# A change to a kernel

A Trainium2 kernel in raw Bass. Each change is traced through the code before it is run; then its result is given, and at the end why.

## The inputs

From the reference program:

~~~python
D_MODEL = 1024
BATCH = 1
SEQ = 512
DEPTH = 1
D_MIX = D_MODEL
D_A = D_MIX // 2
A_GROUPS = 4
A_DH = D_A // A_GROUPS
A_CHUNK = 128
D_B = D_MIX - D_A
B_HEADS = 8
B_DH = D_B // B_HEADS
B_BLOCK = 256
B_TOPK = 3
B_QCHUNK = 64
D_IN_PROJ = 2 * D_A + 3 * D_B
D_PLE = 256
N_GROUPS = 4
EXP_PER_GROUP = 8
N_EXPERTS = N_GROUPS * EXP_PER_GROUP
D_FF_EXP = 256
TOP_K_EXP = 2
MOE_TCHUNK = 2048
EPS = 1e-6
NEG = -1e30
kernel_name = "hymba_gmlp_moba_hiermoe_block"
_drawn_inputs = setup_inputs
def setup_inputs(seed: int = 0) -> dict:
    key = jax.random.key(seed)
    ks = jax.random.split(key, 24)
    f = jnp.float32
    nrm = lambda k, shape, s: jax.random.normal(k, shape, f) * s
    gain = lambda k, shape: 1.0 + 0.05 * jax.random.normal(k, shape, f)
    L = DEPTH
    return {
        "x": jax.random.normal(ks[0], (BATCH, SEQ, D_MODEL), f),
        "p": jax.random.normal(ks[1], (DEPTH, BATCH, SEQ, D_PLE), f),
        "g_mix": gain(ks[2], (L, D_MODEL)),
        "w_in": nrm(ks[3], (L, D_MODEL, D_IN_PROJ), D_MODEL ** -0.5),
        "g_v_a": gain(ks[4], (L, D_A)),
        "w_s": nrm(ks[5], (L, A_GROUPS, A_CHUNK, A_CHUNK), A_CHUNK ** -0.5),
        "b_s": 1.0 + 0.1 * jax.random.normal(ks[6], (L, A_GROUPS, A_CHUNK), f),
        "g_q": gain(ks[7], (L, B_DH)),
        "g_k": gain(ks[8], (L, B_DH)),
        "g_out_a": gain(ks[9], (L, D_A)),
        "g_out_b": gain(ks[10], (L, D_B)),
        "w_out": nrm(ks[11], (L, D_MIX, D_MODEL), D_MIX ** -0.5),
        "g_ffn": gain(ks[12], (L, D_MODEL)),
        "w_group": nrm(ks[13], (L, D_MODEL, N_GROUPS), D_MODEL ** -0.5),
        "w_expert": nrm(ks[14], (L, D_MODEL, N_EXPERTS), D_MODEL ** -0.5),
        "w_gate_e": nrm(ks[15], (L, N_EXPERTS, D_MODEL, D_FF_EXP), D_MODEL ** -0.5),
        "w_up_e": nrm(ks[16], (L, N_EXPERTS, D_MODEL, D_FF_EXP), D_MODEL ** -0.5),
        "w_down_e": nrm(ks[17], (L, N_EXPERTS, D_FF_EXP, D_MODEL), D_FF_EXP ** -0.5),
        "g_ple": gain(ks[18], (L, D_MODEL)),
        "w_ple": nrm(ks[19], (L, D_PLE, D_MODEL), D_PLE ** -0.5),
        "w_ple_gate": nrm(ks[20], (L, D_MODEL, D_MODEL), D_MODEL ** -0.5),
    }
def setup_inputs(seed=0):
    import zlib
    import numpy as np
    out = dict(_drawn_inputs(seed))
    spreads = {}
    factors = {'g_ple': 8.0}
    for name, (base, spread) in spreads.items():
        noise = np.random.default_rng([zlib.crc32(name.encode()), seed]).standard_normal(out[name].shape)
        drawn = base * np.exp(spread * noise) if base else spread * noise
        out[name] = __import__('jax').numpy.asarray(drawn.astype(out[name].dtype))
    for name, factor in factors.items():
        out[name] = (out[name] * factor).astype(out[name].dtype)
    return out
~~~

## The kernel

This version passes the check below. Parts that the changes do not touch are left out, as marked.

~~~python
import concourse.bass as bass
from concourse import mybir
from contextlib import ExitStack
F32 = mybir.dt.float32
BF16 = mybir.dt.bfloat16
F32R = mybir.dt.float32r
I32 = mybir.dt.int32
U32 = mybir.dt.uint32
ALU = mybir.AluOpType
ACT = mybir.ActivationFunctionType
AX = mybir.AxisListType
P = 128
S = 512
D = 1024
NT = S // P
KD = D // P
DA = 512
GA = 4
H, DH = 8, 64
E, FF = 32, 256
NG, EPG = 4, 8
BLK = 64
RING = 6
NPAIR = E // 2
PAIRS = 2 * S
NR = NPAIR + (PAIRS - 1) // BLK + 1
N_SMALL = 13
EPS = 1e-6
NEG = -1e30
BIG = 3e38
SBUF_AT = 16640
MAGIC = float(0x5F3759DF)
def hybrid_layer(nc, x, p, g_mix, w_in, g_v_a, w_s, b_s, g_q, g_k, g_out_a, g_out_b, w_out, g_ffn,
# ... lines 34 to 44 left out
    hn_dram = nc.dram_tensor("hn_rows", [S, D], F32, kind="Internal").ap()
    y_dram = nc.dram_tensor("y_rows", [PAIRS, D], F32, kind="Internal").ap()
    y_v = y_dram.rearrange("(k t p) d -> t p k d", k=2, p=P)
    ctx = ExitStack()
    with ctx:
        place = [SBUF_AT]
        def sb(name, shape, dt=F32):
            at, n = place[0], 2 if dt is BF16 else 4
            for d in shape[1:]:
                n *= d
            place[0] = at + (n + 31) // 32 * 32
            return nc.alloc_sbuf_tensor_at(name, shape, dt, offset=at)
        def sem(name):
            return ctx.enter_context(nc.semaphore(name))
# ... lines 59 to 61 left out
        def fp22(name, first, n):
            return nc.alloc_sbuf_tensor_at(name, [P, n], F32R, offset=mem_at + 4 * first)
# ... lines 64 to 67 left out
        def tiles(tensor):
            return tensor[:, :].rearrange("p (k t) -> p k t", k=8)
        def chunk_pair(tensor):
            return tensor[:, :].rearrange("p (b k n) -> p b k n", b=2, k=KD)
# ... lines 72 to 81 left out
        a2 = mem[:, 24576:36864]
        work = mem[:, 36864:]
        u_a, v_a, q_b, k_b = (a1[:, 4096 + 2048 * c:6144 + 2048 * c].rearrange("p (t n) -> p t n", t=NT)
                              for c in range(4))
        ysq = a1[:, 6144:8192].rearrange("p (j t) -> p j t", j=4)
        kT = a2[:, 8192:10240].rearrange("p (j t) -> p j t", j=4)
        v_b = a2[:, 10240:12288].rearrange("p (t n) -> p t n", t=NT)
        wple = a2[:, 8192:10240].rearrange("p (k n) -> p k n", k=2)
        chunks = (u_a, v_a, q_b, k_b, v_b)
        qTz = work[:, 0:4096].rearrange("p (h t) -> p h t", h=H)
        hnT = work[:, 0:4096].rearrange("p (k t) -> p k t", k=KD)
        pW = work[:, 0:4096].rearrange("p (t n) -> p t n", t=NT)
        p_sb = work[:, 4096:5120].rearrange("p (t n) -> p t n", t=NT)
        probs = work[:, 4096:6144].rearrange("p (i k) -> p i k", i=NT)
        PT = work[:, 6144:8704].rearrange("p (b c q) -> p b c q", b=2, c=10)
        xs = work[:, 6144:8192].rearrange("p (b d) -> p b d", b=2)
        junk = work[:, 5120:6144]
        sqs = work[:, 4096:4608]
        wsT = work[:, 4608:5120].rearrange("p (g t) -> p g t", g=GA)
        wsb = work[:, 8192:8704].rearrange("p (g s) -> p g s", g=GA)
        xg = work[:, 4096:5120]
        xgT = work[:, 5120:6144].rearrange("p (k s) -> p k s", k=KD)
        ysb = work[:, 6144:7168]
        sil = work[:, 8192:8448].rearrange("p (b f) -> p b f", b=2)
        act = work[:, 8448:8704].rearrange("p (b f) -> p b f", b=2)
        aT = work[:, 8704:8960].rearrange("p (b f) -> p b f", b=2)
        yg = [a2[:, b * 2048:(b + 1) * 2048].rearrange("p (k d) -> p k d", k=2) for b in range(2)]
        hpT = a2[:, 4096:6144].rearrange("p (b k t) -> p b k t", b=2, k=KD)
        sg = a2[:, 6144:7168].rearrange("p (b n) -> p b n", b=2)
        gva = sb("gva", [P, DA])
        pT = sb("pT", [P, 2, S])
        ident = sb("ident", [P, P])
        causal = sb("causal", [P, P])
        earlier = sb("earlier", [P, P], BF16)
        ones_b = sb("ones_b", [P, P], BF16)
        ones1 = sb("ones1", [P, 1])
        g3 = sb("g3", [P, 3, KD])
        gqk = sb("gqk", [P, 2])
        goab = sb("goab", [P, 8])
        bs = sb("bs", [P, GA])
        wr = sb("wr", [P, KD, NG + E])
        ss3 = sb("ss3", [P, 3, NT])
        rs = sb("rs", [P, 3, NT])
        ssn = sb("ssn", [P, 3, 32])
        rsn = sb("rsn", [P, 3, 32])
        ssab = sb("ssab", [P, 2, NT])
        rsab = sb("rsab", [P, 2, NT])
        rt = sb("rt", [P, 32])
        nmx = sb("nmx", [P, H * NT])
        rsum = sb("rsum", [P, H * NT])
        rrec = sb("rrec", [P, H * NT])
        scratch = work[:, 5120:8960]
        used = [0]
        def tmp(*shape, rows=P, dt=F32):
            n, at = 1, used[0]
            for d in shape:
                n *= d
            used[0] += n
            assert used[0] <= 3840
            v = scratch[0:rows, at:at + n]
            if dt is not F32:
                v = v.bitcast(dt)
            names = "abc"[:len(shape)]
            return v.rearrange(f"p ({' '.join(names)}) -> p {' '.join(names)}", **dict(zip(names, shape)))
# ... lines 146 to 161 left out
        nr = tmp(NPAIR)
        incl = tmp(NPAIR)
        base = tmp(NPAIR)
        z0 = tmp(E)
        Ri = tmp(NT, E, dt=I32)
        Fi = tmp(NT, E, dt=I32)
        posf = tmp(2, NT)
        posi = tmp(2, NT, dt=I32)
        rndi = tmp(2, NT, dt=I32)
        rowf = tmp(2 * NT)
        rndf = tmp(2 * NT)
        ohs = tmp(2 * NT, P)
        ohb = tmp(2 * NT, NR)
        tbl = tmp(NR)
        tb2 = tmp(NR)
        regf = tmp(4 * NPAIR + 1)
        Mb = sb("Mb", [P, NT, E], BF16)
        cw = sb("cw", [P, 2, NT])
        gidx = sb("gidx", [P, NR], U32)
        sidx = sb("sidx", [P, NR], U32)
        gcol = sb("gcol", [P, 1], U32)
        scol = sb("scol", [P, 1], U32)
        regs = sb("regs", [P, 4 * NPAIR + 1], I32)
        rowv = sb("rowv", [P, 2, NT])
        n64 = sb("n64", [P, EPG])
        odd64 = sb("odd64", [P, NPAIR, 2])
        first = sb("first", [P, EPG])
        slf = sb("slf", [P, P])
        ps = [ctx.enter_context(nc.psum_tensor(f"ps{i}", [P, 512], F32)) for i in range(8)]
        ld_x = [sem(f"ld_x{t}") for t in range(NT)]
        ld_gain = sem("ld_gain")
# ... lines 193 to 199 left out
        ld_wpg = [sem(f"ld_wpg{b}") for b in range(2)]
        ld_xg = sem("ld_xg")
        ld_yg = [sem(f"ld_yg{b}") for b in range(2)]
        st_hn = [sem(f"st_hn{b}") for b in range(2)]
# ... lines 204 to 214 left out
        ws_done = sem("ws_done")
        ws_ready = sem("ws_ready")
        proj_done = sem("proj_done")
        proj_ev = sem("proj_ev")
        qk_ready = sem("qk_ready")
        v_ready = sem("v_ready")
        gq_ready = sem("gq_ready")
        kt_done = sem("kt_done")
# ... lines 223 to 226 left out
        mix_done = sem("mix_done")
        ya_ready = sem("ya_ready")
        sa_done = sem("sa_done")
# ... lines 230 to 233 left out
        nmx_ready = sem("nmx_ready")
        exp_done = sem("exp_done")
# ... lines 236 to 260 left out
        idx_ready = sem("idx_ready")
# ... lines 262 to 286 left out
        ORDER = [2, 3, 1, 4, 0]
        OUT_ORDER = [4, 5, 6, 7, 0, 1, 2, 3]
        block = ctx.enter_context(nc.Block())
        @block.sync
        def _(sp):
            def load_gate(slot, gate):
                sp.dma_start(slots[slot][:, 0], gate).then_inc(ld_gu[slot], 16)
            def load_up(slot, up):
                sp.dma_start(slots[slot][:, 1], up).then_inc(ld_gu[slot], 16)
            def load_down(slot, down):
                for c in range(2):
                    sp.dma_start(slots[slot][:, 2, c * D:c * D + D], down[:, c]).then_inc(ld_down[slot], 16)
            def load_static(e):
                load_gate(e % RING, gate_v[e])
                load_up(e % RING, up_v[e])
                load_down(e % RING, down_v[e])
# ... lines 303 to 336 left out
            for dst, src in small:
                sp.dma_start(dst, src, allow_slow_non_contiguous=True).then_inc(ld_small, 16)
            for n in range(2, 5):
                sp.wait_ge(proj_done, NT * (n - 1))
# ... lines 341 to 354 left out
            def store_rows(t):
                sp.wait_ge(xs_ready[1], t + 1)
                sp.dma_start(hn_dram[t * P:t * P + P], xs[:, t % 2]).then_inc(st_hn[t % 2], 16)
# ... lines 358 to 367 left out
            load_gate(5, gate_v[5])
            sp.wait_ge(ld_xg, 16)
            sp.wait_ge(pw_done, 2 * NT)
            load_up(5, up_v[5])
            sp.wait_ge(idx_ready, 1)
            with sp.Fori(0, 4) as i:
                for pair in range(3):
# ... lines 375 to 379 left out
            sp.dma_start(wpg[:, :, 0:512], wpg_kn[:, :, 0:512]).then_inc(ld_wpg[0], 16)
            rounds = sp.value_load(regs[0:1, 4 * NPAIR:4 * NPAIR + 1], min_val=NPAIR, max_val=NR - 1)
            sp.wait_ge(st_y, 16 * rounds)
            for t in range(NT):
# ... lines 384 to 393 left out
        def _(pool):
            steps = [0]
            def link(ins):
                steps[0] += 1
                ins.then_inc(pool_step, 1)
                pool.wait_ge(pool_step, steps[0])
# ... lines 400 to 408 left out
            for dst, pattern, first_value, mult in ((rowv, [[S, 2], [P, NT]], 1, 1), (n64, [[BLK, EPG]], 0, 0),
                                                    (odd64, [[0, NPAIR], [BLK, 2]], 0, 0),
                                                    (first, [[-1, EPG]], EPG, 0), (slf, [[1, P]], 0, 0)):
                link(pool.iota(dst[:], pattern=pattern, base=first_value, channel_multiplier=mult,
                               allow_small_or_imprecise_dtypes=True))
            pool.memset(ones1[:, :], 1.0).then_inc(consts, 1)
            pool.wait_ge(ws_ready, 1)
            pool.affine_select(out=wsT, in_=wsT, compare_op=ALU.is_ge, fill=0.0, base=0,
                               pattern=[[0, GA], [1, P]], channel_multiplier=-1).then_inc(ws_ready, 1)
            pool.wait_ge(ws_ready, 2)
            pool.memset(qTz[64:128].rearrange("p (j b) t -> p j b t", b=2)[:, :, 0], 0.0).then_inc(qz_zero, 1)
            pool.wait_ge(qz_zero, 1)
            pool.memset(qTz[0:64].rearrange("p (j b) t -> p j b t", b=2)[:, :, 1], 0.0).then_inc(qz_zero, 1)
            for n, k in enumerate(OUT_ORDER):
                pool.wait_ge(wohi_ready, n + 1)
                pool.tensor_tensor(wout_lo[:, k], wout[:, k], wout_hi[:, k], ALU.subtract).then_inc(wolo_ready, 1)
            pool.wait_ge(idx_ready, 1)
            for b in range(2):
                pool.wait_ge(st_hn[b], 32)
            rounds = pool.value_load(regs[0:1, 4 * NPAIR:4 * NPAIR + 1], min_val=NPAIR, max_val=NR - 1)
            pool.indirect_dma_start(out=xg, out_offset=None, in_=hn_dram,
                                    in_offset=bass.IndirectOffsetOnAxis(ap=gidx[:, 0:1], axis=0)).then_inc(ld_xg, 16)
            pool.wait_ge(xgt_done, 2)
            pool.indirect_dma_start(out=xg, out_offset=None, in_=hn_dram,
                                    in_offset=bass.IndirectOffsetOnAxis(ap=gidx[:, 1:2], axis=0)).then_inc(ld_xg, 16)
            def gather(r):
                pool.wait_ge(xgt_done, 2 * r)
                pool.tensor_copy(gcol[:, :], gidx[:, bass.ds(r, 1)]).then_inc(column_ready, 1)
                pool.wait_ge(column_ready, 1)
                pool.sem_clear(column_ready)
                pool.indirect_dma_start(out=xg, out_offset=None, in_=hn_dram,
                                        in_offset=bass.IndirectOffsetOnAxis(ap=gcol[:, :], axis=0))\
                    .then_inc(ld_xg, 16)
            def scatter(r):
                pool.wait_ge(ysb_ready, 2 * r + 4)
                pool.tensor_copy(scol[:, :], sidx[:, bass.ds(r, 1)]).then_inc(column_ready, 1)
                pool.wait_ge(column_ready, 1)
                pool.sem_clear(column_ready)
                pool.indirect_dma_start(out=y_dram, out_offset=bass.IndirectOffsetOnAxis(ap=scol[:, :], axis=0),
                                        in_=ysb, in_offset=None, bounds_check=PAIRS - 1, oob_is_err=False)\
                    .then_inc(st_y, 16)
            with pool.Fori(0, rounds - 1) as r:
                gather(r + 2)
                scatter(r)
            scatter(rounds - 1)
        @block.tensor
        def _(pe):
            mm = nc.tensor.matmul
            def transposes_of_tile(k, t, bank=None):
                pe.wait_ge(xs_ready[k], t + 1)
                back = 2 if k == 0 else 1
                if t >= back:
                    pe.wait_ge(nT_ready[k], t - back + 1)
                rows = xs[:, t % 2].rearrange("p (a k) -> p k a", k=KD)
                bank = 2 * (t % 2) if k == 0 else 4
                for j in range(KD):
                    last = nc.tensor.transpose(ps[bank + j // 4][:, j % 4 * P:j % 4 * P + P], rows[:, j], ident[:, :])
                last.then_inc(xt_done[k], 1)
            pe.wait_ge(consts, 1)
            def project(n, t):
# ... lines 469 to 472 left out
                if m >= 2:
                    pe.wait_ge(proj_ev, m - 1)
                for k in range(KD):
                    if t == 0 and k % 2 == 0:
                        pe.wait_ge(whi_ready, 4 * n + k // 2 + 1)
                        pe.wait_ge(wlo_ready, 4 * n + k // 2 + 1)
                    for a, b in ((x_hi, win_hi), (x_hi, win_lo), (x_lo, win_hi)):
                        last = mm(ps[4 + m % 2][:, :], a[:, k, t * P:t * P + P], b[:, n % 2, k],
                                  start=(k == 0 and a is x_hi and b is win_hi), stop=(k == KD - 1 and a is x_lo))
                last.then_inc(proj_done, 1)
# ... lines 483 to 487 left out
            pe.wait_ge(ld_small, 16 * N_SMALL)
            for g in range(GA):
                last = nc.tensor.transpose(ps[6][:, g * P:g * P + P], wsb[:, g], ident[:, :])
            last.then_inc(ws_done, 1)
            for n in range(1, 5):
                for t in range(NT):
                    project(n, t)
                    if n == 3:
                        pe.wait_ge(qk_ready, NT + t + 1)
                        if t >= 2:
                            pe.wait_ge(kt_ready, t - 1)
                        for j in range(4):
                            last = nc.tensor.transpose(ps[t % 2][:, j * P:j * P + P], k_b[:, t, j * P:j * P + P],
                                                       ident[:, :])
                        last.then_inc(kt_done, 1)
            pe.wait_ge(kt_ready, NT)
            pe.wait_ge(qz_zero, 2)
            for t in range(NT):
                for j in range(4):
                    last = nc.tensor.transpose(ps[t][:, j * P:j * P + P], q_b[:, t, j * P:j * P + P], ident[:, :])
                last.then_inc(qt_done, 1)
            pe.wait_ge(ws_ready, 2)
            pe.wait_ge(v_ready, NT)
            for g in range(GA):
                if g >= 2:
                    pe.wait_ge(ya_ready, g - 1)
                mm(ps[6 + g % 2][:, :], wsT[:, g], v_a[:, :, g * P:g * P + P], start=True, stop=True)\
                    .then_inc(mix_done, 1)
            def scores(hh, i):
                n = hh * NT + i
                if hh:
                    pe.wait_ge(exp_done, n - NT + 1)
                mm(ps[i][:, 0:(i + 1) * P], qTz[:, hh, i * P:i * P + P], kT[:, hh // 2, 0:(i + 1) * P],
                   start=True, stop=True).then_inc(s_done, 1)
            for b in range(2):
                pe.wait_ge(qt_ready[b], NT)
            pe.wait_ge(proj_ev, 5 * NT)
            for i in range(NT):
                scores(0, i)
            def values(hh):
                pe.wait_ge(pt_ready, NT * (hh + 1))
                if hh % 2 == 0:
                    if hh >= 4:
                        pe.wait_ge(yb_ready, hh // 2 - 1)
                        pe.wait_ge(ysq_ready, hh // 2 - 1)
                    else:
                        pe.wait_ge(ya_ready, GA)
                rows = slice(64 * (hh % 2), 64 * (hh % 2) + 64)
                for i in range(NT):
                    for kt in range(i + 1):
                        last = mm(ps[6 + hh // 2 % 2][rows, i * P:i * P + P], v_b[:, kt, hh * DH:hh * DH + DH],
                                  PT[:, hh % 2, i * (i + 1) // 2 + kt], start=(kt == 0), stop=(kt == i))
                last.then_inc(pv_done, 1)
            for hh in range(H):
                for i in range(NT):
# ... lines 543 to 555 left out
            for t in range(NT):
# ... lines 557 to 559 left out
                for j in range(4):
                    last = nc.tensor.transpose(ps[4 + t % 2][:, j * P:j * P + P], u_a[:, t, j * P:j * P + P], ident[:, :])
                last.then_inc(yat_done, 1)
                if t == 1:
                    values(H - 1)
            def squares_of_y_b():
                pe.wait_ge(ysq_ready, 4)
                for t in range(NT):
                    for j in range(4):
                        last = mm(ps[6][:, t:t + 1], ysq[:, j, t * P:t * P + P], ones1[:, :],
                                  start=(j == 0), stop=(j == 3))
                last.then_inc(sb_done, 1)
# ... lines 572 to 595 left out
            def transposes_of_p(t):
                if t == 0:
                    pe.wait_ge(ld_ple, 32)
                else:
                    pe.wait_ge(pp_ready, t)
                for k in range(2):
                    last = nc.tensor.transpose(ps[7][:, k * P:k * P + P], p_sb[:, t, k * P:k * P + P], ident[:, :])
                last.then_inc(pp_done, 1)
# ... lines 604 to 608 left out
            def embedding(t):
                pe.wait_ge(pp_ready, t + 1)
                for half in range(2):
                    n = 2 * t + half
                    if n >= 2:
                        pe.wait_ge(pw_ready, n - 1)
                    for k in range(2):
                        last = mm(ps[n % 2][:, :], pT[:, k, t * P:t * P + P], wple[:, k, half * 512:half * 512 + 512],
                                  start=(k == 0), stop=(k == 1))
                    last.then_inc(pw_done, 1)
# ... lines 619 to 646 left out
            embedding(3)
            pe.wait_ge(idx_ready, 1)
            def transpose_half(half, n):
                rows = xg.rearrange("p (a k) -> p k a", k=KD)
                pe.wait_ge(ld_xg, n)
                for k in range(4):
                    last = nc.tensor.transpose(ps[6 + half][:, k * P:k * P + P], rows[:, 4 * half + k], ident[:, :])
                last.then_inc(xgt_done, 1)
# ... lines 655 to 679 left out
            def pair_rounds(q, pair, loaded):
                rounds = pe.value_load(regs[0:1, bass.ds(q, 1)], min_val=1, max_val=S // BLK)
                before = pe.value_load(regs[0:1, bass.ds(q + NPAIR, 1)], min_val=0, max_val=2 * NR)
                with pe.Fori(0, rounds) as k:
                    expert_round(before + 2 * k, pair, loaded)
# ... lines 685 to 695 left out
            for t in range(NT):
                for half in range(2):
# ... lines 698 to 703 left out
                    for k in range(KD):
# ... lines 705 to 707 left out
                        for a, b in ((hp_hi, wpg_hi), (hp_hi, wpg_lo), (hp_lo, wpg_hi)):
                            last = mm(ps[n % 4][:, :], a[:, t % 2, k], b[:, k, half * 512:half * 512 + 512],
                                      start=(k == 0 and a is hp_hi and b is wpg_hi), stop=(k == KD - 1 and a is hp_lo))
                    last.then_inc(pg_done, 1)
# ... lines 712 to 714 left out
        def _(act_e):
            e_ = nc.scalar
            def squares(k, t):
                e_.activation(junk, h[:, t], ACT.Square, accum_out=ss3[:, k, t:t + 1]).then_inc(sq_done[k], 1)
                act_e.wait_ge(sq_done[k], t + 1)
            act_e.dma_start(g3[:, 0], g_mix[0].rearrange("(p k) -> p k", k=KD)).then_inc(ld_gain, 16)
# ... lines 721 to 723 left out
            def upper_weights(n):
                if n:
                    act_e.wait_ge(ld_win[n % 2], 16 * ((n + 1) // 2))
                if n >= 2:
                    act_e.wait_ge(proj_done, NT * (n - 1))
                for k in range(0, KD, 2):
                    if n == 0:
                        act_e.wait_ge(ld_win0[k // 2], 16)
                    e_.activation(win_hi[:, n % 2, k:k + 2], win[:, n % 2, k:k + 2], ACT.Copy).then_inc(whi_ready, 1)
            def upper_x(t):
                act_e.wait_ge(nT_ready[0], t + 1)
                e_.activation(x_hi[:, :, t * P:t * P + P], xnT[:, :, t * P:t * P + P], ACT.Copy).then_inc(xhi_ready, 1)
            upper_x(0)
            upper_weights(0)
            for n, c in enumerate(ORDER):
                for t in range(NT):
                    m = n * NT + t
                    if n == 0 and t + 1 < NT:
                        upper_x(t + 1)
                    if t == 2 and n + 1 < len(ORDER):
                        upper_weights(n + 1)
                    act_e.wait_ge(proj_done, m + 1)
                    e_.activation(chunks[c][:, t], ps[4 + m % 2][:, :], ACT.Gelu_apprx_tanh if c < 2 else ACT.Copy)\
                        .then_inc(proj_ev, 1)
            act_e.wait_ge(gq_ready, 1)
            for t in range(NT):
                act_e.wait_ge(qt_done, t + 1)
                e_.activation(qTz[64:128].rearrange("p (j b) t -> p j b t", b=2)[:, :, 1, t * P:t * P + P],
                              ps[t][64:128, :].rearrange("p (j t) -> p j t", j=4), ACT.Copy, scale=gqk[64:128, 0:1])\
                    .then_inc(qt_ready[1], 1)
            act_e.wait_ge(ya_ready, GA)
            for t in range(NT):
                e_.activation(junk[:, 0:DA], u_a[:, t], ACT.Square, accum_out=ssab[:, 0, t:t + 1]).then_inc(sa_done, 1)
                act_e.wait_ge(sa_done, t + 1)
            def exps(hh, i):
                n = hh * NT + i
                act_e.wait_ge(nmx_ready, n + 1)
                e_.activation(probs[:, i, 0:(i + 1) * P], ps[i][:, 0:(i + 1) * P], ACT.Exp, bias=nmx[:, n:n + 1],
                              accum_out=rsum[:, n:n + 1]).then_inc(exp_done, 1)
            def squares_of_rows(j):
                act_e.wait_ge(yb_ready, j + 1)
                e_.activation(ysq[:, j], ps[6 + j % 2][:, :], ACT.Square).then_inc(ysq_ready, 1)
            def upper_rows(j):
                act_e.wait_ge(yb_ready, j + 1)
                e_.activation(y_hi[:, 4 + j], yT[:, 4 + j], ACT.Copy).then_inc(ybhi_ready, 1)
            for i in range(NT - 1):
                exps(0, i)
            for hh in range(H):
                for i in range(NT):
                    n = hh * NT + i
                    act_e.wait_ge(pt_done, n + 1)
                    if hh >= 2:
                        act_e.wait_ge(pv_done, hh - 1)
                    e_.activation(PT[:, hh % 2, i * (i + 1) // 2:(i + 1) * (i + 2) // 2].rearrange("p a b -> p (a b)"),
                                  ps[4 + n % 2][:, 0:(i + 1) * P], ACT.Copy).then_inc(pt_ready, 1)
                    if n + NT - 1 < H * NT:
                        exps((n + NT - 1) // NT, (n + NT - 1) % NT)
                    if i == 1:
                        k = OUT_ORDER[hh]
                        act_e.wait_ge(ld_wout[k // 4], 16)
                        e_.activation(wout_hi[:, k], wout[:, k], ACT.Copy).then_inc(wohi_ready, 1)
                    if hh and hh % 2 == 0 and i == 3:
                        squares_of_rows(hh // 2 - 1)
                        upper_rows(hh // 2 - 1)
            for t in range(NT):
                act_e.wait_ge(yat_ready, t + 1)
                c = slice(t * P, t * P + P)
                e_.activation(y_hi[:, 0:4, c], yT[:, 0:4, c], ACT.Copy).then_inc(yahi_ready, 1)
                if t == 1:
                    upper_rows(H // 2 - 1)
            squares_of_rows(H // 2 - 1)
            for t in range(NT):
# ... lines 796 to 799 left out
                act_e.wait_ge(pp_done, t + 1)
                e_.activation(pT[:, :, t * P:t * P + P], ps[7][:, 0:2 * P].rearrange("p (k t) -> p k t", k=2), ACT.Copy)\
                    .then_inc(pp_ready, 1)
            act_e.wait_ge(lgt_done, 1)
            e_.activation(lgT[:, :], ps[6][0:NG + E, :], ACT.Copy).then_inc(lgt_ready, 1)
            act_e.wait_ge(ex_in, 1)
            e_.activation(lg[:, :, 0:NG], lg[:, :, 0:NG], ACT.Exp).then_inc(ex_out, 1)
            act_e.wait_ge(ex_in, 2)
            e_.activation(m12[:, 2], m12[:, 1], ACT.Exp).then_inc(ex_out, 1)
            for n in range(2 * NT):
                act_e.wait_ge(pw_done, n + 1)
                e_.activation(pW[:, n // 2, n % 2 * 512:n % 2 * 512 + 512], ps[n % 2][:, :], ACT.Copy)\
                    .then_inc(pw_ready, 1)
            act_e.wait_ge(idx_ready, 1)
            rounds = act_e.value_load(regs[0:1, 4 * NPAIR:4 * NPAIR + 1], min_val=NPAIR, max_val=NR - 1)
            act_e.sem_inc(ysb_ready, 2)
            def round_of_blocks(r, first):
                for s in range(2):
                    act_e.wait_ge(gu_done, 2 * r + (s + 3))
                    act_e.wait_ge(act_ready, 2 * r + (s + 1))
                    e_.activation(sil[:, s], ps[s][:, 0:P], ACT.Silu).then_inc(sil_ready, 1)
                for s in range(2):
                    act_e.wait_ge(block_done, 2 * r + (s + 3))
# ... lines 823 to 831 left out
            def sigmoids(t):
                for half in range(2):
                    n = 2 * t + half
                    act_e.wait_ge(pg_done, n + 1)
                    if n >= 2:
                        act_e.wait_ge(sg_used, n - 1)
                    e_.activation(sg[:, n % 2], ps[n % 4][:, :], ACT.Sigmoid).then_inc(sg_ready, 1)
            def upper_gate(half):
                act_e.wait_ge(ld_wpg[half], 16)
                c = slice(half * 512, half * 512 + 512)
                for k in range(0, KD, 2):
                    e_.activation(wpg_hi[:, k:k + 2, c], wpg[:, k:k + 2, c], ACT.Copy).then_inc(pghi_ready, 1)
            def squares_of_result(t):
                act_e.wait_ge(h2_ready, 2 * (t + 1))
                squares(2, t)
# ... lines 847 to 849 left out
            for t in range(NT):
                act_e.wait_ge(nT_ready[2], t + 1)
                if t >= 2:
                    act_e.wait_ge(pg_done, 2 * (t - 1))
                e_.activation(hp_hi[:, t % 2], hpT[:, t % 2], ACT.Copy).then_inc(hphi_ready, 1)
                if t == 0:
                    upper_gate(1)
# ... lines 857 to 862 left out
        def _(dve):
            v = nc.vector
            steps = [0]
            def link(ins):
                steps[0] += 1
                ins.then_inc(dve_step, 1)
                dve.wait_ge(dve_step, steps[0])
            def rsqrt(dst, m, n, width):
                t = rt[:, 0:width]
                link(v.tensor_scalar(m, m, 1.0 / n, EPS, ALU.mult, ALU.add))
                link(v.tensor_scalar(dst.bitcast(I32), m.bitcast(I32), 1, None, ALU.logical_shift_right))
                link(v.tensor_scalar(dst.bitcast(I32), dst.bitcast(I32), -1.0, MAGIC, ALU.mult, ALU.add))
                for _ in range(3):
                    link(v.tensor_tensor(t, dst, dst, ALU.mult))
                    link(v.scalar_tensor_tensor(out=t, in0=t, scalar=-0.5, in1=m, op0=ALU.mult, op1=ALU.mult))
                    link(v.scalar_tensor_tensor(out=dst, in0=t, scalar=1.5, in1=dst, op0=ALU.add, op1=ALU.mult))
            def scaled_rows(k, t):
                dve.wait_ge(sq_done[k], t + 1)
                rsqrt(rs[:, k, t:t + 1], ss3[:, k, t:t + 1], D, 1)
                if t >= 2:
                    dve.wait_ge(xt_done[k], t - 1)
                    if k == 1:
                        dve.wait_ge(st_hn[t % 2], 16)
                v.tensor_scalar(xs[:, t % 2], h[:, t], rs[:, k, t:t + 1], None, ALU.mult).then_inc(xs_ready[k], 1)
            def normed(k, t, dst):
                dve.wait_ge(xt_done[k], t + 1)
                bank = 2 * (t % 2) if k == 0 else 4
                for b in range(2):
                    ins = v.tensor_tensor(dst[:, 4 * b:4 * b + 4],
                                          ps[bank + b][:, :].rearrange("p (k t) -> p k t", k=4),
                                          g3[:, k, 4 * b:4 * b + 4].unsqueeze(2).broadcast_to([P, 4, P]), ALU.mult)
                ins.then_inc(nT_ready[k], 1)
            def lower_x(t):
                dve.wait_ge(xhi_ready, t + 1)
                c = slice(t * P, t * P + P)
                v.tensor_tensor(x_lo[:, :, c], xnT[:, :, c], x_hi[:, :, c], ALU.subtract).then_inc(xlo_ready, 1)
            def lower_weights(n):
                for k in range(0, KD, 2):
                    dve.wait_ge(whi_ready, 4 * n + k // 2 + 1)
                    v.tensor_tensor(win_lo[:, n % 2, k:k + 2], win[:, n % 2, k:k + 2], win_hi[:, n % 2, k:k + 2],
                                    ALU.subtract).then_inc(wlo_ready, 1)
# ... lines 904 to 915 left out
            dve.wait_ge(ws_done, 1)
            v.tensor_copy(wsT.rearrange("p g t -> p (g t)"), ps[6][:, :]).then_inc(ws_ready, 1)
            for n, c in enumerate(ORDER[0:3]):
                w = DH if n < 2 else P
                m = DA // w
                for t in range(NT):
                    dve.wait_ge(proj_ev, n * NT + t + 1)
                    link(v.tensor_tensor(sqs, chunks[c][:, t], chunks[c][:, t], ALU.mult))
                    link(v.tensor_reduce(ssn[:, n, t * m:t * m + m], sqs.rearrange("p (a b) -> p a b", b=w),
                                         axis=AX.X, op=ALU.add))
                    if t == 1 and n:
                        lower_weights(n + 1)
                rsqrt(rsn[:, n, 0:NT * m], ssn[:, n, 0:NT * m], w, NT * m)
                for t in range(NT):
# ... lines 930 to 933 left out
                    else:
                        link(ins)
                        v.tensor_tensor(v_a[:, t], v_a[:, t], gva[:, :], ALU.mult).then_inc(v_ready, 1)
            for t in range(NT):
                dve.wait_ge(kt_done, t + 1)
                v.tensor_scalar(kT[:, :, t * P:t * P + P], ps[t % 2][:, :].rearrange("p (j t) -> p j t", j=4),
                                gqk[:, 1:2], None, ALU.mult).then_inc(kt_ready, 1)
                if t == 1:
                    lower_weights(4)
            v.tensor_scalar(gqk[:, 0:1], gqk[:, 0:1], DH ** -0.5, None, ALU.mult).then_inc(gq_ready, 1)
            dve.wait_ge(gq_ready, 1)
            for t in range(NT):
                dve.wait_ge(qt_done, t + 1)
                v.tensor_scalar(qTz[0:64].rearrange("p (j b) t -> p j b t", b=2)[:, :, 0, t * P:t * P + P],
                                ps[t][0:64, :].rearrange("p (j t) -> p j t", j=4), gqk[0:64, 0:1], None, ALU.mult)\
                    .then_inc(qt_ready[0], 1)
            dve.wait_ge(proj_ev, 5 * NT)
            for g in range(GA):
                dve.wait_ge(mix_done, g + 1)
                u = u_a[:, :, g * P:g * P + P]
                v.scalar_tensor_tensor(out=u, in0=ps[6 + g % 2][:, :].rearrange("p (n d) -> p n d", n=NT),
                                       scalar=bs[:, g:g + 1], in1=u, op0=ALU.add, op1=ALU.mult).then_inc(ya_ready, 1)
            def row_max(hh, i):
                n = hh * NT + i
                dve.wait_ge(s_done, n + 1)
                diag = ps[i][:, i * P:i * P + P]
                link(v.tensor_tensor(diag, diag, causal[:, :], ALU.add))
                v.tensor_reduce(nmx[:, n:n + 1], ps[i][:, 0:(i + 1) * P], axis=AX.X, op=ALU.max, negate=True)\
                    .then_inc(nmx_ready, 1)
            for i in range(NT):
                row_max(0, i)
            dve.wait_ge(sa_done, NT)
            rsqrt(rsab[:, 0], ssab[:, 0], DA, NT)
            for t in range(NT):
                v.tensor_scalar(u_a[:, t], u_a[:, t], rsab[:, 0, t:t + 1], None, ALU.mult).then_inc(ya_scaled, 1)
            def scale_probs(n):
                dve.wait_ge(exp_done, n + 1)
                link(v.reciprocal(rrec[:, n:n + 1], rsum[:, n:n + 1]))
                cols = probs[:, n % NT, 0:(n % NT + 1) * P]
                v.tensor_scalar(cols, cols, rrec[:, n:n + 1], None, ALU.mult).then_inc(p_ready, 1)
            def y_b_rows(j):
                dve.wait_ge(pv_done, 2 * j + 2)
                v.tensor_scalar(yT[:, 4 + j], ps[6 + j % 2][:, :], goab[:, 4 + j:5 + j], None, ALU.mult)\
                    .then_inc(yb_ready, 1)
            def lower_rows(j):
                dve.wait_ge(ybhi_ready, j + 1)
                v.tensor_tensor(y_lo[:, 4 + j], yT[:, 4 + j], y_hi[:, 4 + j], ALU.subtract).then_inc(yblo_ready, 1)
# ... lines 981 to 992 left out
            def y_a_tile(t):
                dve.wait_ge(yat_done, t + 1)
                v.tensor_tensor(yT[:, 0:4, t * P:t * P + P], ps[4 + t % 2][:, :].rearrange("p (k t) -> p k t", k=4),
                                goab[:, 0:4].unsqueeze(2).broadcast_to([P, 4, P]), ALU.mult).then_inc(yat_ready, 1)
            def lower_tile(t):
                dve.wait_ge(yahi_ready, t + 1)
                c = slice(t * P, t * P + P)
                v.tensor_tensor(y_lo[:, 0:4, c], yT[:, 0:4, c], y_hi[:, 0:4, c], ALU.subtract).then_inc(yalo_ready, 1)
# ... lines 1001 to 1010 left out
            dve.wait_ge(sb_done, 1)
            v.tensor_copy(ssab[:, 1], ps[6][:, 0:NT]).then_inc(sb_read, 1)
            dve.wait_ge(sb_read, 1)
            rsqrt(rsab[:, 1], ssab[:, 1], DA, NT)
            for t in range(NT):
                for half in range(2):
# ... lines 1017 to 1020 left out
                    v.scalar_tensor_tensor(out=cols, in0=ps[2 * (n % 2) + 1][:, :], scalar=rsab[:, 1, t:t + 1], in1=cols,
                                           op0=ALU.mult, op1=ALU.add).then_inc(h_ready, 1)
                scaled_rows(1, t)
                if t:
# ... lines 1025 to 1030 left out
            def col(a):
                return a.unsqueeze(2)
            def one_hot_of_max(dst, src, top, n):
                link(v.tensor_reduce(top, src, axis=AX.X, op=ALU.max))
                link(v.tensor_tensor(dst, src, col(top).broadcast_to([P, NT, n]), ALU.is_equal))
                link(v.tensor_tensor(dst, dst, first[:, 0:n].unsqueeze(1).broadcast_to([P, NT, n]), ALU.mult))
                link(v.tensor_reduce(r4[:, :, 3], dst, axis=AX.X, op=ALU.max))
                link(v.tensor_tensor(dst, dst, col(r4[:, :, 3]).broadcast_to([P, NT, n]), ALU.is_equal))
# ... lines 1039 to 1051 left out
            for t in range(NT):
                for M, oh in ((M1, oh1), (M2, oh2)):
                    link(v.tensor_tensor(M[:, t].rearrange("p (g e) -> p g e", g=NG), oh_gb[:, t],
                                         oh[:, t:t + 1].broadcast_to([P, NG, EPG]), ALU.mult))
            v.tensor_tensor(Mb[:, :, :], M1[:, :, :], M2[:, :, :], ALU.add).then_inc(mb_ready, 1)
            dve.wait_ge(ex_out, 2)
            link(v.tensor_reduce(r4[:, :, 1], lg[:, :, 0:NG], axis=AX.X, op=ALU.add))
            link(v.tensor_scalar(m12[:, 3], m12[:, 2], 1.0, None, ALU.add))
            link(v.tensor_tensor(r4[:, :, 1], r4[:, :, 1], m12[:, 3], ALU.mult))
            link(v.reciprocal(cw[:, 0], r4[:, :, 1]))
# ... lines 1062 to 1066 left out
            link(v.tensor_tensor(cmp8[:, :, :], cnt[:, :].unsqueeze(2).broadcast_to([P, E, EPG]),
                                 n64[:, :].unsqueeze(1).broadcast_to([P, E, EPG]), ALU.is_gt))
            link(v.tensor_reduce(chunks_of[:, :], cmp8[:, :, :], axis=AX.X, op=ALU.add))
            link(v.tensor_reduce(nr[:, :], chunks_of[:, :].rearrange("p (q b) -> p q b", b=2), axis=AX.X, op=ALU.max))
            link(v.tensor_scalar(nr[:, :], nr[:, :], 1.0, None, ALU.max))
            link(v.tensor_tensor_scan(out=incl[:, :], data0=nr[:, :], data1=nr[:, :], initial=0.0,
                                      op0=ALU.add, op1=ALU.max))
            link(v.tensor_tensor(base[:, :], incl[:, :], nr[:, :], ALU.subtract))
            link(v.scalar_tensor_tensor(out=z0[:, :].rearrange("p (q b) -> p q b", b=2),
                                        in0=base[:, :].unsqueeze(2).broadcast_to([P, NPAIR, 2]), scalar=float(P),
                                        in1=odd64[:, :, :], op0=ALU.mult, op1=ALU.add))
            link(v.tensor_scalar(Fi[:, :, :], Ri[:, :, :], 6, None, ALU.logical_shift_right))
            link(v.tensor_scalar(Ri[:, :, :], Ri[:, :, :], BLK - 1, None, ALU.bitwise_and))
            link(v.scalar_tensor_tensor(out=r32[:, :, :], in0=Fi[:, :, :], scalar=float(P), in1=Ri[:, :, :],
                                        op0=ALU.mult, op1=ALU.add))
            link(v.tensor_tensor(r32[:, :, :], r32[:, :, :], z0[:, :].unsqueeze(1).broadcast_to([P, NT, E]), ALU.add))
            for k, M in ((0, M1), (1, M2)):
                link(v.tensor_tensor(s32[:, :, :], M[:, :, :], r32[:, :, :], ALU.mult))
                link(v.tensor_reduce(posf[:, k], s32[:, :, :], axis=AX.X, op=ALU.add))
            link(v.tensor_copy(posi[:, :, :], posf[:, :, :]))
            link(v.tensor_scalar(rndi[:, :, :], posi[:, :, :], 7, None, ALU.logical_shift_right))
            link(v.tensor_scalar(posi[:, :, :], posi[:, :, :], P - 1, None, ALU.bitwise_and))
            link(v.tensor_copy(rndf[:, :], rndi[:, :, :].rearrange("p k t -> p (k t)")))
            link(v.tensor_copy(rowf[:, :], posi[:, :, :].rearrange("p k t -> p (k t)")))
            link(v.tensor_tensor(ohb[:, :, :], slf[:, 0:NR].unsqueeze(1).broadcast_to([P, 2 * NT, NR]),
                                 rndf[:, :].unsqueeze(2).broadcast_to([P, 2 * NT, NR]), ALU.is_equal))
            link(v.tensor_tensor(ohb[:, :, :], ohb[:, :, :], rowv[:, :, :].rearrange("p k t -> p (k t)").unsqueeze(2)
                                 .broadcast_to([P, 2 * NT, NR]), ALU.mult))
            v.tensor_tensor(ohs[:, :, :], slf[:, :].unsqueeze(1).broadcast_to([P, 2 * NT, P]),
                            rowf[:, :].unsqueeze(2).broadcast_to([P, 2 * NT, P]), ALU.is_equal).then_inc(oh_ready, 1)
            link(v.tensor_copy(regf[:, 0:NPAIR], nr[:, :]))
            link(v.tensor_scalar(regf[:, NPAIR:2 * NPAIR], base[:, :], 2.0, None, ALU.mult))
            for n in range(2):
                link(v.tensor_scalar(regf[:, (2 + n) * NPAIR:(3 + n) * NPAIR], incl[:, :], 2.0, n + 1.0, ALU.mult,
                                     ALU.add))
            link(v.tensor_copy(regf[:, 4 * NPAIR:4 * NPAIR + 1], incl[:, NPAIR - 1:NPAIR]))
            link(v.tensor_copy(regs[:, :], regf[:, :]))
            dve.wait_ge(idx_done, 1)
            link(v.tensor_scalar(tbl[:, :], ps[6][:, 0:NR], -1.0, 0.0, ALU.add, ALU.max))
            link(v.tensor_scalar(tb2[:, :], ps[6][:, 0:NR], float(S), float(-S), ALU.is_gt, ALU.mult))
            link(v.tensor_tensor(gidx[:, :], tbl[:, :], tb2[:, :], ALU.add))
            link(v.tensor_scalar(tb2[:, :], ps[6][:, 0:NR], 0.0, float(4 * PAIRS), ALU.is_equal, ALU.mult))
            v.tensor_tensor(sidx[:, :], tbl[:, :], tb2[:, :], ALU.add).then_inc(idx_ready, 1)
            dve.wait_ge(idx_ready, 1)
            rounds = dve.value_load(regs[0:1, 4 * NPAIR:4 * NPAIR + 1], min_val=NPAIR, max_val=NR - 1)
            def xgt_copy(m, half):
                dve.wait_ge(xgt_done, m)
                v.tensor_tensor(xgT[:, 4 * half:4 * half + 4], ps[6 + half][:, :].rearrange("p (k s) -> p k s", k=4),
                                g3[:, 1, 4 * half:4 * half + 4].unsqueeze(2).broadcast_to([P, 4, P]), ALU.mult)\
                    .then_inc(xgt_ready, 1)
            for half in range(2):
                xgt_copy(half + 1, half)
            with dve.Fori(0, rounds) as r:
                for s in range(2):
                    dve.wait_ge(sil_ready, 2 * r + (s + 1))
                    dve.wait_ge(at_done, 2 * r + (s + 1))
                    v.tensor_tensor(act[:, s], sil[:, s], ps[s][:, P:2 * P], ALU.mult).then_inc(act_ready, 1)
                for s in range(2):
# ... lines 1125 to 1128 left out
            def combine(t):
                dve.wait_ge(ld_yg[t % 2], 16 * (t // 2 + 1))
                for k in range(2):
                    v.scalar_tensor_tensor(out=h[:, t], in0=yg[t % 2][:, k], scalar=cw[:, k, t:t + 1], in1=h[:, t],
                                           op0=ALU.mult, op1=ALU.add).then_inc(h2_ready, 1)
                    dve.wait_ge(h2_ready, 2 * t + k + 1)
            def finish(t):
                for half in range(2):
                    n = 2 * t + half
                    dve.wait_ge(sg_ready, n + 1)
                    c = slice(half * 512, half * 512 + 512)
                    v.tensor_tensor(pW[:, t, c], pW[:, t, c], sg[:, n % 2], ALU.mult).then_inc(sg_used, 1)
                    dve.wait_ge(sg_used, n + 1)
                    last = v.tensor_tensor(h[:, t, c], h[:, t, c], pW[:, t, c], ALU.add)
                    if half == 0:
                        link(last)
                last.then_inc(out_ready, 1)
            def lower_gate(half):
                c = slice(half * 512, half * 512 + 512)
                for k in range(0, KD, 2):
                    dve.wait_ge(pghi_ready, 4 * half + k // 2 + 1)
                    v.tensor_tensor(wpg_lo[:, k:k + 2, c], wpg[:, k:k + 2, c], wpg_hi[:, k:k + 2, c], ALU.subtract)\
                        .then_inc(pglo_ready, 1)
# ... lines 1152 to 1170 left out
_INS = ["x", "p", "g_mix", "w_in", "g_v_a", "w_s", "b_s", "g_q", "g_k", "g_out_a", "g_out_b", "w_out", "g_ffn",
        "w_group", "w_expert", "w_gate_e", "w_up_e", "w_down_e", "g_ple", "w_ple", "w_ple_gate"]
def kernel(**inputs):
# ... lines 1174 to 1178 left out
    for name in _INS:
        a = np.ascontiguousarray(inputs[name])
        arrays[f"in_{name}"] = a
        args.append(nc.dram_tensor(f"in_{name}", a.shape, mybir.dt.from_np(a.dtype), kind="ExternalInput").ap())
    out = nc.dram_tensor("out_h", (1, S, D), F32, kind="ExternalOutput").ap()
# ... lines 1184 to 1187 left out
~~~

## The check

Each version is built for the chip and then run in the instruction-level simulator with its race detector on. The run must end, and the outputs must be finite and agree with the reference within bounds. A version can fail by a data race, a semaphore race, a deadlock, NaN or inf, wrong values, a read of memory that it has not written, or a refusal by the build. The simulator fills memory that was never written with NaN and refuses most reads of bytes that still belong to an earlier tile. The race detector takes semaphore waits and drains, with what follows from them, as order. Queue order serves between TensorE's matmuls and transposes, except in the row-tile case below; on another engine it does not order a compute instruction's write after an earlier compute instruction's read, whatever the distance. It also counts as data races, when nothing orders them, two engines on one PSUM bank and 32-partition quadrant, reads included; two matmuls from different row tiles of one tiling mode into one bank and quadrant; and two Pool instructions in which different Q7 cores both read or both write the same 16 partitions, the cores being counted from each operand's start partition. A wait on an engine's compute instruction covers its earlier compute instructions. Most reads of SBUF or PSUM bytes last written under another tensor's name are refused, padding included.

## Change 1, to the kernel above

~~~diff
--- before.py
+++ after.py
@@ -174,6 +174,7 @@
         ohb = tmp(2 * NT, NR)
         tbl = tmp(NR)
         tb2 = tmp(NR)
+        none = tmp(NR)
         regf = tmp(4 * NPAIR + 1)
         Mb = sb("Mb", [P, NT, E], BF16)
         cw = sb("cw", [P, 2, NT])
@@ -427,17 +428,20 @@
                 pool.wait_ge(st_hn[b], 32)
             rounds = pool.value_load(regs[0:1, 4 * NPAIR:4 * NPAIR + 1], min_val=NPAIR, max_val=NR - 1)
             pool.indirect_dma_start(out=xg, out_offset=None, in_=hn_dram,
-                                    in_offset=bass.IndirectOffsetOnAxis(ap=gidx[:, 0:1], axis=0)).then_inc(ld_xg, 16)
+                                    in_offset=bass.IndirectOffsetOnAxis(ap=gidx[:, 0:1], axis=0),
+                                    bounds_check=S - 1, oob_is_err=False).then_inc(ld_xg, 16)
             pool.wait_ge(xgt_done, 2)
             pool.indirect_dma_start(out=xg, out_offset=None, in_=hn_dram,
-                                    in_offset=bass.IndirectOffsetOnAxis(ap=gidx[:, 1:2], axis=0)).then_inc(ld_xg, 16)
+                                    in_offset=bass.IndirectOffsetOnAxis(ap=gidx[:, 1:2], axis=0),
+                                    bounds_check=S - 1, oob_is_err=False).then_inc(ld_xg, 16)
             def gather(r):
                 pool.wait_ge(xgt_done, 2 * r)
                 pool.tensor_copy(gcol[:, :], gidx[:, bass.ds(r, 1)]).then_inc(column_ready, 1)
                 pool.wait_ge(column_ready, 1)
                 pool.sem_clear(column_ready)
                 pool.indirect_dma_start(out=xg, out_offset=None, in_=hn_dram,
-                                        in_offset=bass.IndirectOffsetOnAxis(ap=gcol[:, :], axis=0))\
+                                        in_offset=bass.IndirectOffsetOnAxis(ap=gcol[:, :], axis=0),
+                                        bounds_check=S - 1, oob_is_err=False)\
                     .then_inc(ld_xg, 16)
             def scatter(r):
                 pool.wait_ge(ysb_ready, 2 * r + 4)
@@ -506,13 +510,6 @@
                 for j in range(4):
                     last = nc.tensor.transpose(ps[t][:, j * P:j * P + P], q_b[:, t, j * P:j * P + P], ident[:, :])
                 last.then_inc(qt_done, 1)
-            pe.wait_ge(ws_ready, 2)
-            pe.wait_ge(v_ready, NT)
-            for g in range(GA):
-                if g >= 2:
-                    pe.wait_ge(ya_ready, g - 1)
-                mm(ps[6 + g % 2][:, :], wsT[:, g], v_a[:, :, g * P:g * P + P], start=True, stop=True)\
-                    .then_inc(mix_done, 1)
             def scores(hh, i):
                 n = hh * NT + i
                 if hh:
@@ -524,6 +521,13 @@
             pe.wait_ge(proj_ev, 5 * NT)
             for i in range(NT):
                 scores(0, i)
+            pe.wait_ge(ws_ready, 2)
+            pe.wait_ge(v_ready, NT)
+            for g in range(GA):
+                if g >= 2:
+                    pe.wait_ge(ya_ready, g - 1)
+                mm(ps[6 + g % 2][:, :], wsT[:, g], v_a[:, :, g * P:g * P + P], start=True, stop=True)\
+                    .then_inc(mix_done, 1)
             def values(hh):
                 pe.wait_ge(pt_ready, NT * (hh + 1))
                 if hh % 2 == 0:
@@ -751,10 +755,6 @@
                 e_.activation(qTz[64:128].rearrange("p (j b) t -> p j b t", b=2)[:, :, 1, t * P:t * P + P],
                               ps[t][64:128, :].rearrange("p (j t) -> p j t", j=4), ACT.Copy, scale=gqk[64:128, 0:1])\
                     .then_inc(qt_ready[1], 1)
-            act_e.wait_ge(ya_ready, GA)
-            for t in range(NT):
-                e_.activation(junk[:, 0:DA], u_a[:, t], ACT.Square, accum_out=ssab[:, 0, t:t + 1]).then_inc(sa_done, 1)
-                act_e.wait_ge(sa_done, t + 1)
             def exps(hh, i):
                 n = hh * NT + i
                 act_e.wait_ge(nmx_ready, n + 1)
@@ -768,6 +768,10 @@
                 e_.activation(y_hi[:, 4 + j], yT[:, 4 + j], ACT.Copy).then_inc(ybhi_ready, 1)
             for i in range(NT - 1):
                 exps(0, i)
+            act_e.wait_ge(ya_ready, GA)
+            for t in range(NT):
+                e_.activation(PT[:, 0, 0:4].rearrange("p c q -> p (c q)"), u_a[:, t], ACT.Square, accum_out=ssab[:, 0, t:t + 1]).then_inc(sa_done, 1)
+                act_e.wait_ge(sa_done, t + 1)
             for hh in range(H):
                 for i in range(NT):
                     n = hh * NT + i
@@ -947,12 +951,6 @@
                 v.tensor_scalar(qTz[0:64].rearrange("p (j b) t -> p j b t", b=2)[:, :, 0, t * P:t * P + P],
                                 ps[t][0:64, :].rearrange("p (j t) -> p j t", j=4), gqk[0:64, 0:1], None, ALU.mult)\
                     .then_inc(qt_ready[0], 1)
-            dve.wait_ge(proj_ev, 5 * NT)
-            for g in range(GA):
-                dve.wait_ge(mix_done, g + 1)
-                u = u_a[:, :, g * P:g * P + P]
-                v.scalar_tensor_tensor(out=u, in0=ps[6 + g % 2][:, :].rearrange("p (n d) -> p n d", n=NT),
-                                       scalar=bs[:, g:g + 1], in1=u, op0=ALU.add, op1=ALU.mult).then_inc(ya_ready, 1)
             def row_max(hh, i):
                 n = hh * NT + i
                 dve.wait_ge(s_done, n + 1)
@@ -962,6 +960,12 @@
                     .then_inc(nmx_ready, 1)
             for i in range(NT):
                 row_max(0, i)
+            dve.wait_ge(proj_ev, 5 * NT)
+            for g in range(GA):
+                dve.wait_ge(mix_done, g + 1)
+                u = u_a[:, :, g * P:g * P + P]
+                v.scalar_tensor_tensor(out=u, in0=ps[6 + g % 2][:, :].rearrange("p (n d) -> p n d", n=NT),
+                                       scalar=bs[:, g:g + 1], in1=u, op0=ALU.add, op1=ALU.mult).then_inc(ya_ready, 1)
             dve.wait_ge(sa_done, NT)
             rsqrt(rsab[:, 0], ssab[:, 0], DA, NT)
             for t in range(NT):
@@ -1104,9 +1108,10 @@
             dve.wait_ge(idx_done, 1)
             link(v.tensor_scalar(tbl[:, :], ps[6][:, 0:NR], -1.0, 0.0, ALU.add, ALU.max))
             link(v.tensor_scalar(tb2[:, :], ps[6][:, 0:NR], float(S), float(-S), ALU.is_gt, ALU.mult))
-            link(v.tensor_tensor(gidx[:, :], tbl[:, :], tb2[:, :], ALU.add))
-            link(v.tensor_scalar(tb2[:, :], ps[6][:, 0:NR], 0.0, float(4 * PAIRS), ALU.is_equal, ALU.mult))
-            v.tensor_tensor(sidx[:, :], tbl[:, :], tb2[:, :], ALU.add).then_inc(idx_ready, 1)
+            link(v.tensor_tensor(tb2[:, :], tbl[:, :], tb2[:, :], ALU.add))
+            link(v.tensor_scalar(none[:, :], ps[6][:, 0:NR], 0.0, float(4 * PAIRS), ALU.is_equal, ALU.mult))
+            link(v.tensor_tensor(gidx[:, :], tb2[:, :], none[:, :], ALU.add))
+            v.tensor_tensor(sidx[:, :], tbl[:, :], none[:, :], ALU.add).then_inc(idx_ready, 1)
             dve.wait_ge(idx_ready, 1)
             rounds = dve.value_load(regs[0:1, 4 * NPAIR:4 * NPAIR + 1], min_val=NPAIR, max_val=NR - 1)
             def xgt_copy(m, half):
~~~

### Trace

1. The hunks in order.
   - `none = tmp(NR)`: 32 more floats of `scratch`, and `regf` moves up by 32.
   - The two opening gathers and `gather(r)` get `bounds_check=S - 1, oob_is_err=False`; destination `xg`, semaphore `ld_xg`.
   - PE: the four spatial-mix matmuls (reads `wsT`, `v_a`; banks 6 and 7; `mix_done`) move from before `scores(0, i)` to after.
   - ACT: the squares of `u_a` move after `exps(0, 0..2)`; their discarded output goes from `junk[:, 0:DA]` to `PT[:, 0, 0:4]`.
   - DVE: the `ya_ready` products move after `row_max(0, 0..3)`.
   - DVE index tail: `tb2` rewritten in place, `none` holds the 4096 offset, and both `gidx` and `sidx` add it.

2. Space for `none`. NR = 16 + 1023 // 64 + 1 = 32. The printed `tmp` calls from `nr` to `regf` sum to 1785 before the change: 80 through `z0`, 256 for `Ri` and `Fi`, 24 and 16 for the small ones, 1024 `ohs`, 256 `ohb`, 64 tables, 65 `regf`. The calls in lines 146 to 161 are left out, so the full total against 3840 cannot be formed. The growth is 128 bytes per partition, inside the already allocated `scratch`.

3. Index arithmetic. An empty slot has `ps[6]` = 0: `tbl` = 0, `tb2` = 0, `none` = 4096, so `gidx` = `sidx` = 4096. A slot holding value 1 gives `gidx` 0. A slot holding 513 gives `tbl` 512, `tb2` -512, `gidx` 0. A slot holding 1024 gives 511. Valid indices stay within S - 1 = 511 and nonnegative for U32. Each op that feeds another is in `link`, and `sidx` increments `idx_ready` last, with `gidx` already waited for. `none` is written before both of its reads. This arithmetic is right.

4. Does a skipped gather row leave unwritten bytes in `xg`? `xg = work[:, 4096:5120]`, and `p_sb = work[:, 4096:5120]` is exactly the same 1024 floats, fully read by `transposes_of_p` for t = 0..3 after `ld_ple`. `scratch` begins at 5120 and does not touch them. Skipped rows of round 0 therefore hold finite p values under the same backing view, and later rounds hold earlier rows. In the transposes finite values stay finite. Their results land in rows whose `sidx` is 4096 > PAIRS - 1 = 1023, which the scatter drops. The inner lines of `expert_round` are left out; what the printed lines show carries no fault here.

5. Can the new order deadlock? PE: q transposes, then `scores(0, 0..3)` after `qt_ready[0]`, `qt_ready[1]` and `proj_ev` 20. DVE supplies `qt_ready[0]` and ACT supplies `qt_ready[1]`, both needing only `qt_done` and `gq_ready`. DVE then takes `s_done` 1..4 and gives `nmx_ready` 1..4. PE issues mix 0 and 1 without needing `ya_ready`; DVE gives `ya_ready` 1 and 2, which release mix 2 and 3. ACT takes `nmx_ready` 1..3, then `ya_ready` 4, then gives `sa_done` 4, which DVE awaits after its products. Every wait has a supplier that is ahead of it; no cycle.

6. PSUM. Scores use banks 0..3 and mix uses 6 and 7. `row_max(0, 3)` works on bank 3 while ACT reads banks 0..2, each released by its own `nmx_ready`. `values(0)` writes bank 6 only after `ya_ready` 4, the last DVE read of banks 6 and 7. Mix 2 rewrites bank 6 after `ya_ready` 1. No bank conflict among these.

7. The new discard target. `PT[:, 0, 0:4]` is work 6144:6656. `PT` is next written by ACT in the head loop, starting at 6144. Each square is followed by `act_e.wait_ge(sa_done, t + 1)`, so the four squares are ordered among themselves and before the first `PT` copy. The old user `xs` at 6144:8192 was read by PE before `xt_done[0]`, which feeds `nT_ready[0]`, awaited by ACT in `upper_x`. The target holds. The reason for it is that `junk` at 5120:5632 is `probs[:, 2]`, which is now already live.

8. The same aliasing question for the other operands of the moved code: what does `probs` cover? `probs = work[:, 4096:6144]` as four rows of 512: row 0 at 4096:4608, row 1 at 4608:5120, row 2 at 5120:5632. `wsT = work[:, 4608:5120]` occupies exactly row 1. `exps(0, 1)` writes `probs[:, 1, 0:256]`, work 4608:4864, which is `wsT[:, 0]` (4608:4736) and `wsT[:, 1]` (4736:4864).

9. Is that write ordered with the mix matmuls that read `wsT`? Before the change ACT ran `act_e.wait_ge(ya_ready, GA)` ahead of every `exps`; `ya_ready` 4 follows `mix_done` 4, so all `wsT` reads were finished. That wait now stands after `exps(0, 2)`. What ACT has before `exps(0, 1)` is `nmx_ready` 2, which follows `s_done` 2, the completion of `scores(0, 1)`. On PE the mix matmuls come after `scores(0, 3)`, so `s_done` 2 says nothing about them. In the other direction, PE waits before mix 0 for `ws_ready` 2 and `v_ready` 4, both long met, and for mix 1 nothing more. Neither carries an ACT `exp_done`. Engines have separate streams synchronised only through semaphores, as the Trainium skill's architecture page says, so mix 0 and mix 1 reading 4608:4864 and `exps(0, 1)` writing it have no order either way.

10. Remaining pairs. `exps(0, 0)` writes 4096:4224, old `sqs`, whose DVE uses precede `nmx_ready`. `exps(0, 2)` writes 5120:5504, outside `wsT`. Mix 2 and 3 read 4864:5120; `probs` row 1 writes at most 256 columns, so those groups escape. `exps(0, 3)` comes inside the head loop, after ACT's `ya_ready` wait, and touches row 3 only. The overlap is confined to groups 0 and 1.

11. Weighing. The index and bounds changes work on the printed lines, and the reorder has no cycle. The displaced `ya_ready` wait leaves the write of `probs[:, 1]` over `wsT[:, 0:2]` unordered with two PE reads. The accesses occur in every run with no semaphore path, well before the gathers. Wrong mixing values could follow if the exponentials land first, but the missing order is what the detector meets first. The forecast is a data race in SBUF.

Verdict before the run: it fails with a data race (chance of passing: 4 in 100).

### Result

The version failed with a data race.

~~~text
RaceCondition: Single-core race (core 0)
WRITE(mem_50) without proper synchronization with prior op READ(mem_50) which is PE instruction #553, but this WRITE is only synchronized with PE instructions through #550.
Prior Instruction I-1225 :  PE Matmult wait:S[v_ready]>=4 out=[dt.float32@ps6_set:[[512, 128], [1, 512]]] in=[dt.float32@mem_50_set+18432:[[45824, 128], [512, 4], [1, 128]], dt.float32@mem_50_set+41472:[[45824, 128], [1, 128]]] start_tensor_calc=True stop_tensor_calc=True tile_size=(128, 128) tile_position=(0, 0)  update:S[mix_done]++1
Current Instruction I-2750 : ACT Activation wait:S[nmx_ready]>=2 out=[dt.float32@mem_50_set+41472:[[45824, 128], [1, 256]], dt.float32@rsum_80_set+1:[[32, 128], [1, 1]]] in=[dt.float32@ps1_set:[[512, 128], [1, 256]], dt.float32@nmx_79_set+1:[[32, 128], [1, 1]], 1, 0] func=ActivationFunctionType.Exp  update:S[exp_done]++1
~~~

## Trying a fix

Step 9 found this fault. PE #553 is mix group 0, reading `wsT[:, 0]` at 41472 = 36864 + 4608; I-2750 is `exps(0, 1)`, writing 256 columns there, ordered only through #550, `scores(0, 1)`. One repair is to have `mix_done` 2 before that write.

~~~diff
--- before.py
+++ after.py
@@ -768,4 +768,6 @@
                 e_.activation(y_hi[:, 4 + j], yT[:, 4 + j], ACT.Copy).then_inc(ybhi_ready, 1)
             for i in range(NT - 1):
+                if i == 1:
+                    act_e.wait_ge(mix_done, 2)
                 exps(0, i)
             act_e.wait_ge(ya_ready, GA)
~~~

`mix_done` 2 completes both reads of work 4608:4864 before ACT overwrites it; groups 2 and 3 read above 4864. PE reaches those two matmuls without any `exp_done` or `ya_ready`, so no cycle arises, and increments 3 and 4 follow the counted ones. The moved squares and head order keep their waits. The remaining risk is a fault hidden later, in the bounds-checked gathers or left-out `scratch` views. Chance of passing: 88 in 100.

The patched version passed the check.

The run confirms that the wait removes the reported race and that no later fault stops the check; the patched version was not run on a chip. The patch cures the fault. It gives up the overlap of `exps(0, 1)` and what follows on ACT with mix groups 0 and 1. Issuing those two groups before `scores(0, 1)` would also order them, at the price of part of the reorder. No run tested a count of 1 in place of 2.

## Why change 1 failed

The deciding rule, that engines are ordered only through semaphores, is in the Trainium skill's architecture page. Before the change, `act_e.wait_ge(ya_ready, GA)` stood ahead of every `exps`, and `ya_ready` 4 follows `mix_done` 4, so it protected all of `wsT`. A chip could be harmed too: exponentials landing first would replace mixing weights. That is not run.

The trace in hindsight. Steps 8 and 9 decided it: the alias of `wsT` with `probs` row 1, and the moved `ya_ready` wait. The `wsT[:, 1]` read by the g = 1 matmul was likewise unordered, though the message names only the first pair; the count of 2 covers both. Step 2 left the full `scratch` total open and step 4 noted that `expert_round` lines are left out. The patched version keeps `none`, the bounded gathers, the moved blocks and the `PT` discard target, so its pass shows that the `scratch` total left open in step 2 stays within the assert, and the simulator accepts what steps 3 to 7 cleared. No second fault was named.

To carry over. When a block is moved past others together with its semaphore wait, list every buffer that the wait protected through aliased views, including operands such as `wsT` that the diff moves but does not rename. Check each against the reads and writes that now precede the wait.
